# A change to a kernel

A Trainium2 kernel in raw Bass. Each change is traced through the code before it is run; then its result is given, and at the end why.

## The inputs

From the reference program:

~~~python
D_MODEL = 1024
BATCH = 1
SEQ = 512
DEPTH = 2
HEAD_DIM = 64
SSD_WIDTH = D_MODEL // 2
SSD_HEADS = SSD_WIDTH // HEAD_DIM
SSD_GROUPS = 2
SSD_STATE = 128
SSD_CONV = 4
SSD_CHUNK = 128
SSD_CONV_DIM = SSD_WIDTH + 2 * SSD_GROUPS * SSD_STATE
SB_WIDTH = D_MODEL // 4
SB_HEADS = SB_WIDTH // HEAD_DIM
SB_BLOCK = 128
NSA_WIDTH = D_MODEL // 4
NSA_HEADS = NSA_WIDTH // HEAD_DIM
CMP_LEN = 32
CMP_STRIDE = 16
SEL_BLOCK = 64
SEL_TOPK = 16
WINDOW = 512
NSA_QBLOCK = 128
FORCE_SCORE = 1e9
MIX_WIDTH = SSD_WIDTH + SB_WIDTH + NSA_WIDTH
ROT_DIM = HEAD_DIM // 4
ROPE_THETA = 500000.0
PEER_HEADS = 8
N_KEYS = 128
N_EXPERTS = N_KEYS * N_KEYS
PEER_TOPK = 16
PEER_QDIM = 256
PEER_TOKEN_BLOCK = 128
NORM_EPS = 1e-6
IN_SIZES = (SSD_WIDTH, SSD_CONV_DIM, SSD_HEADS, 3 * SB_WIDTH, NSA_WIDTH, 6 * HEAD_DIM, 3 * NSA_HEADS)
IN_DIM = sum(IN_SIZES)
IN_SPLITS = tuple(sum(IN_SIZES[:i + 1]) for i in range(len(IN_SIZES) - 1))
kernel_name = "hybrid_ssd_stickbreak_nsa_peer"
def setup_inputs(seed: int = 0) -> dict:
    key = jax.random.key(seed)
    ks = jax.random.split(key, 24)
    L, D = DEPTH, D_MODEL
    nrm = lambda k, shape, scale: jax.random.normal(k, shape, jnp.float32) * scale
    dt0 = jnp.exp(jax.random.uniform(ks[5], (L, SSD_HEADS), jnp.float32, math.log(1e-3), math.log(1e-1)))
    return {
        "x": nrm(ks[0], (BATCH, SEQ, D), 1.0),
        "norm1_w": 1.0 + nrm(ks[1], (L, D), 0.02),
        "w_in": nrm(ks[2], (L, D, IN_DIM), D ** -0.5),
        "conv_w": nrm(ks[3], (L, SSD_CONV, SSD_CONV_DIM), SSD_CONV ** -0.5),
        "conv_b": nrm(ks[4], (L, SSD_CONV_DIM), 0.02),
        "dt_bias": dt0 + jnp.log(-jnp.expm1(-dt0)),
        "a_log": jnp.log(jax.random.uniform(ks[6], (L, SSD_HEADS), jnp.float32, 1.0, 16.0)),
        "d_skip": 1.0 + nrm(ks[7], (L, SSD_HEADS), 0.02),
        "ssd_norm_w": 1.0 + nrm(ks[8], (L, SSD_WIDTH), 0.02),
        "sb_out_w": 1.0 + nrm(ks[9], (L, SB_WIDTH), 0.02),
        "nsa_q_norm_w": 1.0 + nrm(ks[10], (L, HEAD_DIM), 0.02),
        "nsa_k_norm_w": 1.0 + nrm(ks[11], (L, 3, HEAD_DIM), 0.02),
        "nsa_cmp_pos": nrm(ks[12], (L, 2, CMP_LEN, HEAD_DIM), 0.1),
        "nsa_cmp_w": nrm(ks[13], (L, 2, CMP_LEN * HEAD_DIM, HEAD_DIM), (CMP_LEN * HEAD_DIM) ** -0.5),
        "nsa_out_w": 1.0 + nrm(ks[14], (L, NSA_WIDTH), 0.02),
        "w_out": nrm(ks[15], (L, MIX_WIDTH, D), MIX_WIDTH ** -0.5),
        "norm2_w": 1.0 + nrm(ks[16], (L, D), 0.02),
        "peer_w_q": nrm(ks[17], (L, D, PEER_HEADS * PEER_QDIM), D ** -0.5),
        "peer_sub_keys": nrm(ks[18], (L, 2, N_KEYS, PEER_QDIM // 2), (PEER_QDIM // 2) ** -0.5),
        "peer_u": nrm(ks[19], (L, N_EXPERTS, D), D ** -0.5),
        "peer_v": nrm(ks[20], (L, N_EXPERTS, D), (PEER_HEADS * PEER_TOPK) ** -0.5),
    }
def setup_inputs(seed=0):
    import zlib
    import numpy as np
    out = dict(_drawn_inputs(seed))
    spreads = {}
    factors = {'conv_b': 2.833,
     'd_skip': 6.479,
     'ssd_norm_w': 3.981,
     'sb_out_w': 5.266,
     'nsa_q_norm_w': 5.759,
     'nsa_k_norm_w': 6.968,
     'nsa_out_w': 5.031,
     'norm2_w': 8.0}
    for name, (base, spread) in spreads.items():
        noise = np.random.default_rng([zlib.crc32(name.encode()), seed]).standard_normal(out[name].shape)
        drawn = base * np.exp(spread * noise) if base else spread * noise
        out[name] = __import__('jax').numpy.asarray(drawn.astype(out[name].dtype))
    for name, factor in factors.items():
        out[name] = (out[name] * factor).astype(out[name].dtype)
    return out
~~~

## The kernel

This version passes the check below. Parts that the changes do not touch are left out, as marked.

~~~python
from contextlib import ExitStack
import numpy as np
import concourse.bass as bass
from concourse import mybir
DEPTH, SEQ, D, P = 2, 512, 1024, 128
BLOCKS = SEQ // P
KT = D // P
HD = 64
SSD_W, SSD_H, SSD_N, TAPS = 512, 8, 128, 4
SB_H, NSA_H = 4, 4
CMP_LEN, CMP_STRIDE, CMP_PAD = 32, 16, 32
PEER_H, TOPK, KEYS = 8, 16, 128
EXPERTS = KEYS * KEYS
SLOTS = PEER_H * TOPK
# ... lines 15 to 20 left out
S_XS, S_B, S_C, S_Z, S_SBQ, S_SBK, S_VB, S_NA, S_CMP, S_OUT, S_Q = 0, 2, 3, 4, 6, 7, 8, 10, 12, 13, 17
W_SLOTS = 25
W_RING = 3
GROUPS = [(0, 0, 2), (0, 2, 2), (1, 0, 2), (1, 2, 2)]
# ... lines 25 to 63 stand in the diff
    return out
ROW_OF = placement()
CONST, PARAM = {}, {}
def packed(pieces, table):
    at, parts = 0, []
    for name, piece in pieces.items():
        piece = np.asarray(piece, np.float32)
        table[name] = (at, at + piece.shape[-1])
# ... lines 72 to 74 left out
def constants():
    i = np.arange(P)
    row, col = i[:, None], i[None, :]
    last = np.arange(CMP_PAD) * CMP_STRIDE + CMP_LEN - 1
# ... lines 79 to 186 left out
ORDER = [{name: i for i, (name, *_) in enumerate(p)} for p in PHASES]
assert all(len(o) == len(p) for o, p in zip(ORDER, PHASES))
def slots(n):
    work = np.array([max(cost) + .5 for _, *cost in PHASES[n]])
    lo, route, hi = beside(n)
    at, out = ORDER[n]["r0"], []
    for part, lo, hi in ((work[:at], lo, route), (work[at:], route, hi)):
# ... lines 194 to 203 stand in the diff
            if i < GROUPS_OF_FOUR:
                out += [(f"h{b}.{i}", at), (f"s{b}.{i}", at)]
            if 0 <= i - 1 < GROUPS_OF_FOUR:
                out.append((f"w{b}.{i - 1}", at))
# ... lines 208 to 216 stand in the diff
def trunk(nc, x_dram, const_dram, param_dram, w_dram, u_dram, v_dram, out_dram):
    fp32, u32 = mybir.dt.float32, mybir.dt.uint32
    ALU, ACT, AX = mybir.AluOpType, mybir.ActivationFunctionType, mybir.AxisListType
    V, S, T, G = nc.vector, nc.scalar, nc.tensor, nc.gpsimd
    ctx = ExitStack()
    with ctx:
        def sb(name, shape, dt=fp32):
            return ctx.enter_context(nc.sbuf_tensor(name, shape, dt))
        fixed_consts = CONST["tri"][0]
# ... lines 226 to 228 left out
        def const(name):
            lo, hi = CONST[name]
            return consts[:, lo:hi] if hi <= fixed_consts else part("consts", hi - lo, lo - fixed_consts)
        def param(name):
            lo, hi = PARAM[name]
            return params[:, lo:hi]
        h2, rows = sb("h2", [P, D]), sb("rows", [P, ROWS, D])
        dots, gel, wgt = (sb(n, [P, 2, SLOTS]) for n in ("dots", "gel", "wgt"))
        idx = sb("idx", [P, 2, 2 * SLOTS], u32)
# ... lines 238 to 245 left out
        at = [0]
# ... lines 247 to 257 left out
        def part(name, n, skip=0):
            lo = lo_of[name] + skip
# ... lines 260 to 262 left out
        ident, iota, iota16 = const("ident"), const("iota"), const("iota")[:, 0:TOPK]
# ... lines 264 to 267 left out
        early_X = pairs(part("X", 2 * D))
# ... lines 269 to 275 left out
        first_keyT, weightT = sb("first_keyT", [P, P]), arena[:, 2 * KEYS * P:2 * KEYS * P + P]
# ... lines 277 to 305 left out
        at_r = [0]
# ... lines 307 to 319 left out
        BANKS = 6
        banks = [ctx.enter_context(nc.psum_tensor(f"bank{i}", [P, 512], fp32)) for i in range(BANKS)]
        sems = {}
        def sig(name):
            if name not in sems:
                sems[name] = ctx.enter_context(nc.semaphore(name))
            return sems[name]
        placed, taken, free_in = {}, [0] * BANKS, [-1000] * (BANKS - 1)
        def take(pe, name, done, n=None):
# ... lines 329 to 336 stand in the diff
                pe.wait_ge(sig(f"bank{n}_free"), taken[n])
            taken[n] += 1
            placed[name] = (n, taken[n])
            return banks[n]
        def full(ins, name):
            return ins.then_inc(sig(f"bank{placed[name][0]}_full"), 1)
        def wait_full(eng, name):
            n, count = placed[name]
            eng.wait_ge(sig(f"bank{n}_full"), count)
            return banks[n]
        def freed(ins, name):
            return ins.then_inc(sig(f"bank{placed[name][0]}_free"), 1)
        def wait_freed(eng, name):
            n, count = placed[name]
            eng.wait_ge(sig(f"bank{n}_free"), count)
# ... lines 352 to 357 left out
        class InOrder:
            def __init__(self, eng, name):
                self.eng, self.sem, self.n = eng, sig(name), 0
# ... lines 361 to 364 left out
            def upto(self, n):
                self.eng.wait_ge(self.sem, n)
            def __call__(self, ins):
                self.upto(self.put(ins))
        class Phases:
            def __init__(self, names, slot_of, tracks):
                self.names, self.slot_of = names, slot_of
                self.tracks = [[t, next(t, None)] for t in tracks]
                self.done = 0
            def run(self, count):
                while self.done < count:
                    for track in self.tracks:
                        while track[1] == self.names[self.done]:
                            track[1] = next(track[0], None)
                    self.done += 1
                if count == len(self.names):
                    assert all(at is None for _, at in self.tracks), self.tracks
            def after(self, slot):
                self.run(int((self.slot_of <= slot).sum()))
            def all(self):
# ... lines 385 to 396 stand in the diff
        quarter = [slice(b * 256, (b + 1) * 256) for b in range(4)]
        def wide(n, kb):
            _, f, nb = GROUPS[n]
            return min(nb, f + nb - kb) * P
        def col_of(n, kb):
            return kb // 2 * 512 + kb % 2 * GROUPS[n][2] * P
        def banked(n):
            _, f, nb = GROUPS[n]
            return [[(kb, col_of(n, kb) - col_of(n, lo), wide(n, kb)) for kb in range(lo, min(lo + 2, f + nb))] for lo in range(0, f + nb, 2)]
# ... lines 406 to 415 stand in the diff
            return rows[:, row]
        def wait_rows_used(eng, s):
            if KIND[s] == "u":
                eng.wait_ge(sig("u_used"), NTH_OF_KIND[s] + 1)
            elif BY_VECTOR[NTH_OF_KIND[s]]:
# ... lines 421 to 430 stand in the diff
            l, f, nb = GROUPS[n]
            W = nb * P
# ... lines 433 to 454 left out
            def tokens(name, b, i, done, width=256):
# ... lines 456 to 458 left out
                for k in range(KT):
                    last = T.matmul(out[:, 0:width], HT[:, k, blk[b]], cols(i)[:, k, 0:width], start=(k == 0), stop=(k == KT - 1))
                full(last, f"{n}.{name}")
            def head():
                for b in range(nb):
# ... lines 464 to 471 stand in the diff
                    if j == 0:
                        for b in range(nb):
                            for half in range(2):
                                wait_freed(pe, f"{n}.h{b}{half}")
# ... lines 476 to 483 left out
            def ssd():
# ... lines 485 to 501 left out
                for b in range(nb):
                    for g_ in range(2):
# ... lines 504 to 507 left out
                        for h in range(4):
                            at_h = 8 * b + 4 * g_ + h
# ... lines 510 to 518 left out
                    if f or b:
                        out = take(pe, f"{n}.yo{b}", f"ya{b}")
                        wait_freed(pe, f"{n}.st{b - 1}" if b else f"{n - 1}.st{GROUPS[n - 1][2] - 1}")
# ... lines 522 to 651 left out
            def attention():
                for k in range(8 * nb + 5):
# ... lines 654 to 671 left out
                    if 0 <= k - 5 < 8 * nb:
# ... lines 673 to 677 left out
                        lo = HD * (i // NSA_H)
# ... lines 679 to 682 left out
            def out_():
# ... lines 684 to 696 left out
                for k in range(2 * PEER_H + 2):
                    yield f"r{k}"
                    if k == 0:
                        for b in range(nb):
                            for half in range(2):
                                wait_freed(pe, f"{n}.n{b}{half}")
                    if k < 2 * PEER_H:
                        features("q", k, S_Q + k // 2, f"r{k + 1}")
                    if k >= 2:
                        m = k - 2
                        out = take(pe, f"{n}.sc{m}", f"r{m + 3}")
                        wait_freed(pe, f"{n}.q{m}")
                        for b in range(nb):
                            last = T.matmul(out[:, blk[b]], qT[m % 2][:, blk[b]], param("keys")[:, m % 2 * P:(m % 2 + 1) * P],
# ... lines 711 to 745 stand in the diff
                        for half in range(2):
# ... lines 747 to 763 stand in the diff
                    i = before(t)[0]
                    if at_t == by_tensor[0]:
                        pe.wait_ge(sig("x_done"), b)
                    pe.wait_ge(sig("diag"), i + 1)
                    row = wait_row(pe, s)
                    for half in range(2):
                        at_h = slice(half * 512, (half + 1) * 512)
# ... lines 771 to 780 stand in the diff
            here = slice(f * P, f * P + W)
            def copy(dst, src, **k):
                return S.activation(dst, src, ACT.Copy, **k)
            def squares(dst, src, name, b):
                return S.activation(dst, src, ACT.Square, accum_out=sm["ss" + name][:, b:b + 1])
            def rstd(name, width, hi, lo=0):
                out = sm["rs" + name][:, lo:hi]
                chain(S.activation(out, sm["ss" + name][:, lo:hi], ACT.Ln, scale=1.0 / width, bias=const("eps")))
                return S.activation(out, out, ACT.Exp, scale=-0.5)
            def diagonal(name, b, at_d):
                made(copy(dg[:, at_d + b], ident, scale=sm["rs" + name][:, b:b + 1]), "diag" + name)
            def head():
# ... lines 793 to 800 stand in the diff
                    if l == 0:
                        act.wait_ge(sig(f"x_in{f // 2}"), 16)
# ... lines 803 to 910 left out
            def stick_w():
                for h in range(SB_H):
                    yield f"sw{h}"
                    bank = wait_full(act, f"{n}.so{h}")
                    at_h = SSD_W + h * HD
# ... lines 916 to 938 left out
            def keys():
                for b in range(nb):
                    yield f"ne{b}"
# ... lines 942 to 949 stand in the diff
                yield "ke"
                bank = wait_full(act, f"{n}.kt")
                freed(copy(kbd, bank[:, 0:64]), f"{n}.kt")
# ... lines 953 to 958 left out
            def attention():
                for k in range(2, 8 * nb + 5):
                    yield f"t{k}"
                    if k - 2 < 8 * nb:
# ... lines 963 to 969 left out
                        freed(S.activation(probs[j % 2][:, 0:width], wait_full(act, f"{n}.s{j}")[:, 0:width], ACT.Exp,
# ... lines 971 to 986 left out
            def out_():
# ... lines 988 to 998 left out
                for k in range(1, 2 * PEER_H + 3):
# ... lines 1000 to 1006 left out
                    if k >= 3:
# ... lines 1008 to 1011 left out
                        freed(copy(sc_s[m % 2][:, 0:nb].rearrange("p b k -> p (b k)"), bank[:, 0:W]), f"{n}.sc{m}")
                yield "g1"
# ... lines 1014 to 1035 stand in the diff
                            ins = S.activation(hot[:, t], iota, ACT.Abs, scale=-1.0, bias=first_keyT[:, at_t:at_t + 1])
                        chain(ins)
                        made(S.activation(hot, hot, ACT.Relu, scale=-1.0, bias=1.0), "hot1")
# ... lines 1039 to 1082 stand in the diff
            def tt(out, in0, in1, op=ALU.mult):
                return V.tensor_tensor(out, in0, in1, op)
            def evacuate(name, b, weight):
                for half in range(2):
                    bank = wait_full(dve, f"{n}.{name}{b}{half}")
                    freed(tt(HT[:, 4 * half:4 * half + 4, blk[b]], bank[:].rearrange("p (k t) -> p k t", k=4),
                             over(param(weight)[:, 4 * half:4 * half + 4], P)), f"{n}.{name}{b}{half}")
            def head():
                for b in range(nb):
# ... lines 1092 to 1099 stand in the diff
                    yield f"cv{i}"
                    tap = lambda t: param("conv_w")[:, i * TAPS + t:i * TAPS + t + 1]
                    wait_freed(dve, f"{n}.f{i}")
# ... lines 1103 to 1105 left out
                    for t in range(1, TAPS):
                        ins = V.scalar_tensor_tensor(xbc[:, i, 0:W], xin[:, i, t:t + W], tap(t), xbc[:, i, 0:W], ALU.mult, ALU.add)
# ... lines 1108 to 1113 left out
            def ssd():
# ... lines 1115 to 1147 left out
                for b in range(nb):
# ... lines 1149 to 1158 left out
                    if f or b:
                        bank = wait_full(dve, f"{n}.yo{b}")
                        dve.wait_ge(sig("ed"), nth(n, "ed", 1))
                        chain(tt(y, y, wait_full(dve, f"{n}.yd{b}")[:], ALU.add))
# ... lines 1163 to 1165 left out
                    else:
                        freed(tt(y, wait_full(dve, f"{n}.yd{b}")[:], y, ALU.add), f"{n}.yd{b}")
# ... lines 1168 to 1359 left out
            def route():
                for k in range(4, 23):
                    yield f"r{k}"
                    rows = []
                    m, c, d = k - 4, cand_at(k), cand_at(k - 1)
                    if m < 2 * PEER_H:
                        h, half = divmod(m, 2)
# ... lines 1367 to 1380 left out
                    if m < 2 * PEER_H:
                        h, half = divmod(m, 2)
# ... lines 1383 to 1394 left out
                first, second = picked[:, 0, 0:nb], picked[:, 1, 0:nb]
                chain(V.scalar_tensor_tensor(second, first, float(KEYS), second, ALU.mult, ALU.add))
                made(V.tensor_scalar(idx[:, n % 2, 0:nb * SLOTS], second.rearrange("p b s -> p (b s)"), float(l * EXPERTS), None, ALU.add), "idx")
                yield "g2"
                dve.wait_ge(sig("g_exp"), nth(n, "g_exp", 1))
                some = slice(0, PEER_H * nb)
                by_h = lambda name: sm[name][:, some].rearrange("p (b h) -> p b h", b=nb)
                chain(V.tensor_reduce(by_h("gsum"), g3, AX.X, ALU.add))
                chain(V.reciprocal(sm["grec"][:, some], sm["gsum"][:, some]))
# ... lines 1404 to 1449 stand in the diff
                    if at_s == 0:
                        dve.wait_ge(sig("rs5"), nth(m, "rs5", 1))
                        dve.wait_ge(sig("gate"), nth(m, "gate", 1))
                        dve.wait_ge(sig("n2w_in"), 16 * (GROUPS[m][0] + 1))
# ... lines 1454 to 1457 left out
                    row = wait_row(dve, s)
                    if at_s == 0 and b >= 2:
# ... lines 1460 to 1471 stand in the diff
                if KIND[s] == "v":
                    t, b, at_t = v_slot(s)
                    Xb = x_of(b)
                    if BY_VECTOR[t]:
                        row = wait_row(dve, s)
                        dve.wait_ge(sig("weights"), (b * SLOTS + at_t) // TOPK + 1)
                        if before(t)[1]:
                            dve.wait_ge(sig("v_used_vector"), before(t)[1])
                        made(V.scalar_tensor_tensor(Xb, row, wgt[:, b % 2, at_t:at_t + 1], Xb, ALU.mult, ALU.add), "v_used_vector")
                    if at_t == SLOTS - 1:
# ... lines 1482 to 1491 stand in the diff
            heads = lambda t: t.rearrange("p (h d) -> p h d", d=HD)
            def all_():
# ... lines 1494 to 1502 stand in the diff
                else:
                    made(G.memset(xin[:, :, 0:TAPS - 1], 0.0), "carry")
                if f + nb < BLOCKS:
                    yield "xt0"
                    wait_freed(pool, f"{n}.f7")
                    G.tensor_copy(tail, xin[:, :, W:W + TAPS - 1]).then_inc(sig("tail"), 1)
                    pool.wait_ge(sig("tail"), tails(n))
# ... lines 1510 to 1545 stand in the diff
                        for row in range(at_r, at_r + 2):
# ... lines 1547 to 1562 stand in the diff
            for n, (l, f, nb) in enumerate(GROUPS):
                for i in range(W_SLOTS):
                    at_n = n * W_SLOTS + i
                    if n and i == 0 and l > GROUPS[n - 1][0]:
                        sy.wait_ge(sig("gate"), nth(n, "gate", 0))
                        sy.dma_start(params[:], param_dram[l, :, 0:few]).then_inc(sig("params_in"), 16)
# ... lines 1569 to 1575 stand in the diff
                        sy.dma_start(params[:], param_dram[0, :, 0:few]).then_inc(sig("params_in"), 16)
                    if at_n >= W_RING:
                        m, j = divmod(at_n - W_RING, W_SLOTS)
                        wait_full(sy, f"{m}.{slot_end(GROUPS[m][2])[j]}")
                    sy.dma_start(w_ring[:, at_n % W_RING], w_dram[l, i]).then_inc(sig(f"w_in{at_n % W_RING}"), 16)
# ... lines 1581 to 1588 stand in the diff
            for b in range(BLOCKS):
                sy.wait_ge(sig(f"out{b}"), 16)
        with nc.Block() as block:
            @block.tensor
            def _(pe):
                tensor_program(pe)
            @block.scalar
            def _(act):
                scalar_program(act)
            @block.vector
            def _(dve):
                vector_program(dve)
            @block.gpsimd
            def _(pool):
                pool_program(pool)
            @block.sync
            def _(sy):
# ... lines 1606 to 1620 left out
~~~

## The check

Each version is built for the chip and then run in the instruction-level simulator with its race detector on. The run must end, and the outputs must be finite and agree with the reference within bounds. A version can fail by a data race, a semaphore race, a deadlock, NaN or inf, wrong values, a read of memory that it has not written, or a refusal by the build. The simulator fills memory that was never written with NaN and refuses most reads of bytes that still belong to an earlier tile.

## Change 1, to the kernel above

~~~diff
--- before.py
+++ after.py
@@ -25,39 +25,53 @@
 STEPS = len(GROUPS)
 MOST = 2 * P
 STAGE = 2 * SLOTS
-STAGES = [("u", 0, 1), ("u", 1, None), ("v", 1, 2), ("u", 2, 3), ("u", 3, None), ("v", 3, None)]
-GATHERS = STAGE * len(STAGES)
-DENSE = 2
+DENSE_STEP = 2
+LAG = TOPK + 4
 FOUR, GROUPS_OF_FOUR = 4, P // 4
 ROWS, DIAG_RING = 12, 5
 BESIDE_HOTS, BESIDE_STREAM, STREAM = 10, 6, 3
 EARLY = 40
-DIAG_LEAD, POOL_LAG = 2, 8
+DIAG_LEAD, POOL_LAG = 2, 4
 ALONE = 18
+def gathers():
+    out = []
+    for t in range(DENSE_STEP * STAGE + LAG):
+        out.append(("u", *divmod(t, STAGE), t))
+        if t >= LAG:
+            out.append(("v", *divmod(t - LAG, STAGE), t))
+    out += [("u", *divmod(t, STAGE), t) for t in range(DENSE_STEP * STAGE + LAG, STEPS * STAGE)]
+    return out + [("v", STEPS - 1, r, STEPS * STAGE + r) for r in range(STAGE)]
+GATHER = gathers()
+GATHERS = len(GATHER)
+KIND = [kind for kind, *_ in GATHER]
 def beside(n):
-    at = [e for e, (_, _, m) in enumerate(STAGES) if m == n][0]
-    lo, hi = STAGE * at + (2 if STAGES[at][0] == "u" else 8), STAGE * (at + 1) - 16
-    return lo, lo + (hi - lo) * 58 // 100, hi
-def of_vector(e, r):
-    n = STAGES[e][2]
-    if r < ALONE:
-        return True
-    if n is None:
-        return r % 4 == 3
-    return r % 8 != 0 if STAGE * e + r < beside(n)[1] else r % 3 == 0
-KIND = [STAGES[s // STAGE][0] for s in range(GATHERS)]
+    lo, hi = STAGE * (n - 1) + LAG + 2, STAGE * n - (3 if n <= DENSE_STEP else 14)
+    return lo, lo + (hi - lo) * (54 if n <= DENSE_STEP else 78) // 100, hi
+def of_vector(m, r, slot):
+    if m == STEPS - 1:
+        return r < ALONE or r % 4 == 3
+    n = slot // STAGE + 1
+    lo, route, _ = beside(n)
+    return r % 2 == 1 if lo <= slot < route else r % 16 == 15
 NTH_OF_KIND = [KIND[:s].count(KIND[s]) for s in range(GATHERS)]
-V_SLOTS = [s for s in range(GATHERS) if KIND[s] == "v"]
-BY_VECTOR = [of_vector(s // STAGE, s % STAGE) for s in V_SLOTS]
+BY_VECTOR = [of_vector(m, r, slot) for kind, m, r, slot in GATHER if kind == "v"]
 VECTOR_SUMS = [0, *(int(n) for n in np.cumsum(BY_VECTOR))]
+TIME = [slot - .5 if s + 1 < GATHERS and GATHER[s + 1][3] == slot else slot for s, (*_, slot) in enumerate(GATHER)]
+U_AT, V_AT = ([s for s in range(GATHERS) if KIND[s] == kind] for kind in "uv")
+HEADS = STEPS * STAGE // TOPK
+GELU_AT = {U_AT[TOPK * h + TOPK - 1] + 1: h for h in range(HEADS)}
+WEIGHTS_AT = {U_AT[TOPK * h + TOPK + 1] if h < HEADS - 1 else U_AT[-1] + 2: h for h in range(HEADS)}
+def rows_for(s):
+    kind, m, r, slot = GATHER[s]
+    if slot < DENSE_STEP * STAGE + LAG:
+        return range(6) if kind == "u" else range(6, ROWS)
+    if kind == "v":
+        return range(ROWS)
+    return range(BESIDE_HOTS if m == DENSE_STEP or r < EARLY else BESIDE_STREAM)
 def placement():
     had, uses, out = [None] * ROWS, [0] * ROWS, []
     for s in range(GATHERS):
-        e, r = divmod(s, STAGE)
-        rows = ROWS
-        if STAGES[e][0] == "u":
-            rows = BESIDE_HOTS if STAGES[e][2] is not None or r < EARLY else BESIDE_STREAM
-        row = min(range(rows), key=lambda i: -1 if had[i] is None else had[i])
+        row = min(rows_for(s), key=lambda i: -1 if had[i] is None else had[i])
         uses[row] += 1
         out.append((row, uses[row], had[row]))
         had[row] = s
@@ -194,10 +208,10 @@
         out += list(lo + (np.cumsum(part) - part) / part.sum() * (hi - lo))
     return np.array(out)
 SLOT_OF = [np.arange(len(PHASES[0])) / 100 - 100] + [slots(n) for n in range(1, STEPS)]
-def dense_phases(d):
-    first = STAGE * [e for e, (kind, m, _) in enumerate(STAGES) if kind == "u" and m == 2 * d][0]
+def dense_phases():
+    first = STAGE * DENSE_STEP
     out = []
-    for b, lo, hi in ((0, first + 162, first + STAGE - 4), (1, first + STAGE + 2, first + STAGE + EARLY + 3)):
+    for b, lo, hi in ((0, beside(DENSE_STEP + 1)[1] + 3, first + STAGE - 2), (1, first + STAGE + 2, first + STAGE + EARLY + 3)):
         out += [(f"x{b}", lo), (f"xt{b}", lo), (f"xe{b}", lo)]
         for i in range(GROUPS_OF_FOUR + 2):
             at = lo + 1 + (hi - lo - 1) * i / (GROUPS_OF_FOUR + 2)
@@ -208,9 +222,9 @@
     lo, hi = first + STAGE + EARLY + 4, first + 2 * STAGE + 4
     out += [(f"d{j}", lo + (hi - lo) * j / (KEYS // 2)) for j in range(KEYS // 2)]
     return out + [("xa", hi + 1)]
-DENSE_PHASES = [dense_phases(d) for d in range(DENSE)]
-DENSE_SLOT = [np.array([at for _, at in p]) for p in DENSE_PHASES]
-DENSE_ORDER = [{name: i for i, (name, _) in enumerate(p)} for p in DENSE_PHASES]
+DENSE_PHASES = dense_phases()
+DENSE_SLOT = np.array([at for _, at in DENSE_PHASES])
+DENSE_ORDER = {name: i for i, (name, _) in enumerate(DENSE_PHASES)}
 PER = dict(carry=1, conv=8, xbc=8, dtp=1, dt_log=1, dtA=1, acs=1, ed=1, sb_ln=4, softplus=4, sqq=1, rsq=1, sqc=1, rsc=1, roped=1, sgate=1,
            cmp_z=1, k2=1, cmp_e=1, cmp_p=1, rs5=1, top=16, g_sub=1, g_exp=1, gate=1, idx=1)
 PER_BLOCK = dict(diag1=1, x_dt=1, x_dec=1, xskip=1, y=1, diag2=1, diag3=1, diag4=1, diag5=1, row_max=8, att_o=8, nsa_y=1, h2=1)
@@ -329,8 +343,8 @@
             if n is None:
                 n = free_in.index(min(free_in))
                 run = name.split(".")[0]
-                if run[0] == "d":
-                    free_in[n] = DENSE_SLOT[int(run[1:])][DENSE_ORDER[int(run[1:])][done]]
+                if run == "dense":
+                    free_in[n] = DENSE_SLOT[DENSE_ORDER[done]]
                 else:
                     free_in[n] = SLOT_OF[int(run)][ORDER[int(run)][done]]
             if taken[n]:
@@ -385,12 +399,24 @@
                 self.run(len(self.names))
         def trunk_run(n, tracks):
             return Phases([name for name, *_ in PHASES[n]], SLOT_OF[n], tracks)
-        def dense_run(d, tracks):
-            return Phases([name for name, _ in DENSE_PHASES[d]], DENSE_SLOT[d], tracks)
-        def starts(s):
-            e, r = divmod(s, STAGE)
-            n = STAGES[e][2] if r == 0 else None
-            return n, STAGES[e][1] // 2 if n is not None and STAGES[e][0] == "u" else None
+        def dense_run(tracks):
+            return Phases([name for name, _ in DENSE_PHASES], DENSE_SLOT, tracks)
+        class Beside:
+            def __init__(self, trunk_tracks, dense_track):
+                self.trunk_tracks, self.dense_track, self.runs = trunk_tracks, dense_track, []
+                trunk_run(0, trunk_tracks(0)).all()
+            def starts(self, s):
+                kind, m, r, _ = GATHER[s]
+                if kind == "u" and r == 0 and m + 1 < STEPS:
+                    self.runs.append(trunk_run(m + 1, self.trunk_tracks(m + 1)))
+                    if m == DENSE_STEP and self.dense_track:
+                        self.runs.append(dense_run([self.dense_track()]))
+            def after(self, time):
+                for run in self.runs:
+                    run.after(time)
+            def all(self):
+                for run in self.runs:
+                    run.all()
         def over(scalars, n):
             return scalars.unsqueeze(len(scalars.shape)).to_broadcast([*scalars.shape, n])
         blk = [slice(b * P, (b + 1) * P) for b in range(BLOCKS)]
@@ -406,10 +432,10 @@
         def before(v):
             return v - VECTOR_SUMS[v], VECTOR_SUMS[v]
         def u_slot(s):
-            return NTH_OF_KIND[s], *divmod(NTH_OF_KIND[s], SLOTS)
+            _, m, r, _ = GATHER[s]
+            return NTH_OF_KIND[s], 2 * m + r // SLOTS, r % SLOTS
         def v_slot(s):
-            t = NTH_OF_KIND[s]
-            return t, 2 * STAGES[s // STAGE][1] + t % STAGE // SLOTS, t % SLOTS
+            return u_slot(s)
         def wait_row(eng, s):
             row, use, _ = ROW_OF[s]
             eng.wait_ge(sig(f"row_in{row}"), 16 * use)
@@ -421,10 +447,8 @@
                 eng.wait_ge(sig("v_used_vector"), before(NTH_OF_KIND[s])[1] + 1)
             else:
                 eng.wait_ge(sig("v_used"), before(NTH_OF_KIND[s])[0] + 1)
-        def stream_use(d, j):
-            return d * len(range(j % STREAM, KEYS // 2, STREAM)) + j // STREAM + 1
-        def wait_down(eng, d, pairs_of_rows):
-            eng.wait_ge(sig("down"), d * (KEYS // 2) + pairs_of_rows)
+        def wait_down(eng, pairs_of_rows):
+            eng.wait_ge(sig("down"), pairs_of_rows)
         def tails(n):
             return sum(f + nb < BLOCKS for _, f, nb in GROUPS[:n + 1])
         def tensor_tracks(pe, n):
@@ -464,8 +488,7 @@
                     yield f"n1t{b}"
                     if n == 0 and b == 0:
                         pe.wait_ge(sig("consts_in"), 16)
-                    if f == 0 and b == 0:
-                        pe.wait_ge(sig("more_consts_in"), 16 * (l + 1))
+                        pe.wait_ge(sig("more_consts_in"), 16)
                     turned("h", b, x_of(f + b), lambda k: ("diag1", 0), "n1e")
                 for j, (what, *at_u) in enumerate(units(nb)):
                     yield f"u{j}"
@@ -711,35 +734,33 @@
                                             start=True, stop=True)
                         full(last, f"{n}.sc{m}")
             return [head(), ssd(), stick_z(), stick_r(), stick_o(), keys(), compressed(), attention(), out_()]
-        def tensor_dense(pe, d):
-            m = 2 * d
+        def tensor_dense(pe):
             for b in range(2):
                 yield f"xt{b}"
-                out = take(pe, f"d{d}.x{b}", f"xe{b}")
-                pe.wait_ge(sig("weights"), PEER_H * (2 * m + b + 1))
-                pe.wait_ge(sig("decoded"), 2 * d + b + 1)
+                out = take(pe, f"dense.x{b}", f"xe{b}")
+                pe.wait_ge(sig("weights"), PEER_H * (2 * DENSE_STEP + b + 1))
+                pe.wait_ge(sig("decoded"), b + 1)
                 for i in range(2):
                     T.transpose(out[:, blk[i]], keys_of[:, i], ident)
-                full(T.transpose(out[:, blk[2]], wgt[:, b], ident), f"d{d}.x{b}")
+                full(T.transpose(out[:, blk[2]], wgt[:, b], ident), f"dense.x{b}")
                 for i in range(GROUPS_OF_FOUR):
                     yield f"s{b}.{i}"
-                    at_g = (2 * d + b) * GROUPS_OF_FOUR + i
-                    out = take(pe, f"d{d}.s{b}.{i}", f"w{b}.{i}")
+                    at_g = b * GROUPS_OF_FOUR + i
+                    out = take(pe, f"dense.s{b}.{i}", f"w{b}.{i}")
                     pe.wait_ge(sig("hot1"), at_g + 1)
                     pe.wait_ge(sig("hot2"), at_g + 1)
                     for t in range(FOUR):
                         last = T.matmul(out[:, blk[t]], hots[i % 2][:, 0, t], hots[i % 2][:, 1, t], start=True, stop=True)
-                    full(last, f"d{d}.s{b}.{i}")
+                    full(last, f"dense.s{b}.{i}")
             for j in range(KEYS // 2):
                 yield f"d{j}"
                 if j == 0:
-                    outs = [take(pe, f"d{d}.a{half}", "xa") for half in range(2)]
+                    outs = [take(pe, f"dense.a{half}", "xa") for half in range(2)]
                     sums = [[acc[:, 0:512], acc[:, 512:1024]], outs]
                     for b in range(2):
-                        wait_freed(pe, f"d{d}.s{b}.{GROUPS_OF_FOUR - 1}")
-                    if d:
-                        pe.wait_ge(sig("x_done"), 2 * m)
-                pe.wait_ge(sig(f"stream{j % STREAM}"), 16 * stream_use(d, j))
+                        wait_freed(pe, f"dense.s{b}.{GROUPS_OF_FOUR - 1}")
+                    pe.wait_ge(sig("x_done"), 2 * DENSE_STEP)
+                pe.wait_ge(sig(f"stream{j % STREAM}"), 16 * (j // STREAM + 1))
                 for i in range(2):
                     key, row = 2 * j + i, rows[:, BESIDE_STREAM + 2 * (j % STREAM) + i]
                     for b in (1, 0):
@@ -747,17 +768,12 @@
                             last = T.matmul(sums[b][half][:, 0:512], gates[b][:, key], row[:, 512 * half:512 * half + 512],
                                             start=(key == 0), stop=(key == KEYS - 1))
                             if key == KEYS - 1 and b:
-                                full(last, f"d{d}.a{half}")
+                                full(last, f"dense.a{half}")
                 made(last, "down")
         def tensor_program(pe):
-            trunk_run(0, tensor_tracks(pe, 0)).all()
-            run = spread = None
+            beside_them = Beside(lambda n: tensor_tracks(pe, n), lambda: tensor_dense(pe))
             for s in range(GATHERS):
-                n, d = starts(s)
-                if n is not None:
-                    run = trunk_run(n, tensor_tracks(pe, n))
-                if d is not None:
-                    spread = dense_run(d, [tensor_dense(pe, d)])
+                beside_them.starts(s)
                 if KIND[s] == "v" and not BY_VECTOR[NTH_OF_KIND[s]]:
                     t, b, at_t = v_slot(s)
                     by_tensor = [q for q in range(SLOTS) if not BY_VECTOR[t - at_t + q]]
@@ -771,10 +787,8 @@
                         last = T.matmul(acc[:, at_h], diag[:, i % DIAG_RING], row[:, at_h],
                                         start=(at_t == by_tensor[0]), stop=(at_t == by_tensor[-1]))
                     made(last, "v_used")
-                run.after(s)
-                spread.after(s)
-            run.all()
-            spread.all()
+                beside_them.after(TIME[s])
+            beside_them.all()
         def scalar_tracks(act, n, chain):
             l, f, nb = GROUPS[n]
             W = nb * P
@@ -793,8 +807,7 @@
                 yield "n1a"
                 if n == 0:
                     act.wait_ge(sig("consts_in"), 16)
-                if f == 0:
-                    act.wait_ge(sig("more_consts_in"), 16 * (l + 1))
+                    act.wait_ge(sig("more_consts_in"), 16)
                 if l:
                     act.wait_ge(sig("x_done"), f + nb)
                 for b in range(nb):
@@ -942,8 +955,8 @@
                     bank = wait_full(act, f"{n}.nt{b}")
                     copy(nqT[:, :, blk[b]], bank[:, 0:256].rearrange("p (a t) -> p a t", a=2), scale=SCALE)
                     freed(copy(nkT[:, :, blk[f + b]], bank[:, 256:512].rearrange("p (a t) -> p a t", a=2)), f"{n}.nt{b}")
-                if f == 0:
-                    act.wait_ge(sig("cache_zero"), l + 1)
+                if n == 0:
+                    act.wait_ge(sig("cache_zero"), 1)
                 bank = wait_full(act, f"{n}.kc")
                 freed(copy(kcvcT[:, here], bank[:, 0:W]), f"{n}.kc")
             def compressed():
@@ -1014,22 +1027,22 @@
                 act.wait_ge(sig("g_sub"), nth(n, "g_sub", 1))
                 made(S.activation(g[:, n % 2, 0:nb * SLOTS], g[:, n % 2, 0:nb * SLOTS], ACT.Exp), "g_exp")
             return [head(), conv(), ssd(), stick_l(), stick_e(), stick_w(), norms(), keys(), compressed(), attention(), attended(), out_()]
-        def scalar_dense(act, d, chain):
-            n = 2 * d + 1
+        def scalar_dense(act, chain):
+            n = DENSE_STEP + 1
             for b in range(2):
                 yield f"xe{b}"
-                bank = wait_full(act, f"d{d}.x{b}")
-                if d or b:
-                    act.wait_ge(sig("hot2"), (2 * d + b) * GROUPS_OF_FOUR)
+                bank = wait_full(act, f"dense.x{b}")
+                if b:
+                    act.wait_ge(sig("hot2"), b * GROUPS_OF_FOUR)
                 S.activation(first_keyT[:], bank[:, 0:P], ACT.Copy)
                 S.activation(second_keyT[b], bank[:, P:2 * P], ACT.Copy)
-                freed(S.activation(weightT, bank[:, 2 * P:3 * P], ACT.Copy), f"d{d}.x{b}")
-                wait_freed(act, f"d{d}.x{b}")
+                freed(S.activation(weightT, bank[:, 2 * P:3 * P], ACT.Copy), f"dense.x{b}")
+                wait_freed(act, f"dense.x{b}")
                 for i in range(GROUPS_OF_FOUR + 1):
                     if i < GROUPS_OF_FOUR:
                         yield f"h{b}.{i}"
                         if i >= 2:
-                            wait_full(act, f"d{d}.s{b}.{i - 2}")
+                            wait_full(act, f"dense.s{b}.{i - 2}")
                         hot = hots[i % 2][:, 0]
                         for t in range(FOUR):
                             at_t = FOUR * i + t
@@ -1039,44 +1052,40 @@
                     if i:
                         yield f"w{b}.{i - 1}"
                         if i == 1 and b == 0:
-                            act.wait_ge(sig("spilled"), 16 * (d + 1))
+                            act.wait_ge(sig("spilled"), 16)
                             wait_freed(act, f"{n}.n11")
                         if i == 1 and b == 1:
                             act.wait_ge(sig("gate"), nth(n, "gate", 1))
-                        bank = wait_full(act, f"d{d}.s{b}.{i - 1}")
+                        bank = wait_full(act, f"dense.s{b}.{i - 1}")
                         four = slice(FOUR * (i - 1), FOUR * i)
                         freed(S.activation(gates[b][:, :, four].rearrange("p i t -> p t i"), bank[:].rearrange("p (t i) -> p t i", t=FOUR), ACT.Copy),
-                              f"d{d}.s{b}.{i - 1}")
+                              f"dense.s{b}.{i - 1}")
         def scalar_program(act):
             chain = InOrder(act, "scalar_chain")
-            trunk_run(0, scalar_tracks(act, 0, chain)).all()
-            run = spread = None
+            beside_them = Beside(lambda n: scalar_tracks(act, n, chain), lambda: scalar_dense(act, chain))
             for s in range(GATHERS):
-                n, d = starts(s)
-                if n is not None:
-                    run = trunk_run(n, scalar_tracks(act, n, chain))
-                if d is not None:
-                    spread = dense_run(d, [scalar_dense(act, d, chain)])
-                if s % TOPK == 0 and s and KIND[s - 1] == "u":
-                    u, b, at_s = u_slot(s - TOPK)
+                beside_them.starts(s)
+                if s in GELU_AT:
+                    u, b, at_s = u_slot(U_AT[TOPK * GELU_AT[s]])
                     act.wait_ge(sig("u_used"), u + TOPK)
                     if b >= 2:
                         act.wait_ge(sig("weights"), u // TOPK + 1 - 2 * PEER_H)
                     made(S.activation(gel[:, b % 2, at_s:at_s + TOPK], dots[:, b % 2, at_s:at_s + TOPK], ACT.Gelu), "gelu")
-                ahead = s + DIAG_LEAD
-                for v in (range(s, ahead + 1) if s % STAGE == 0 else (ahead,)):
-                    if v < GATHERS and v // STAGE == s // STAGE and KIND[v] == "v" and not BY_VECTOR[NTH_OF_KIND[v]]:
-                        t, b, at_t = v_slot(v)
+                if KIND[s] == "v":
+                    first = NTH_OF_KIND[s] if GATHER[s][1:3] in ((0, 0), (STEPS - 1, 0)) else NTH_OF_KIND[s] + DIAG_LEAD
+                    for t in range(first, min(NTH_OF_KIND[s] + DIAG_LEAD + 1, len(V_AT))):
+                        if BY_VECTOR[t] or GATHER[V_AT[t]][1] // (STEPS - 1) > GATHER[s][1] // (STEPS - 1):
+                            continue
+                        _, b, at_t = v_slot(V_AT[t])
                         i = before(t)[0]
                         act.wait_ge(sig("weights"), (b * SLOTS + at_t) // TOPK + 1)
-                        wait_down(act, b // 4, KEYS // 2)
+                        if b // 2 == STEPS - 1:
+                            wait_down(act, KEYS // 2)
                         if i >= DIAG_RING:
                             act.wait_ge(sig("v_used"), i - DIAG_RING + 1)
                         made(S.activation(diag[:, i % DIAG_RING], ident, ACT.Copy, scale=wgt[:, b % 2, at_t:at_t + 1]), "diag")
-                run.after(s)
-                spread.after(s)
-            run.all()
-            spread.all()
+                beside_them.after(TIME[s])
+            beside_them.all()
         def vector_tracks(dve, n, chain):
             l, f, nb = GROUPS[n]
             W = nb * P
@@ -1092,8 +1101,7 @@
                     yield f"n1e{b}"
                     if b == 0:
                         dve.wait_ge(sig("params_in"), 16 * (l + 1))
-                        if f == 0:
-                            dve.wait_ge(sig("more_consts_in"), 16 * (l + 1))
+                        dve.wait_ge(sig("more_consts_in"), 16)
                     evacuate("h", b, "n1w")
             def conv():
                 for i in range(KT):
@@ -1404,46 +1412,40 @@
                 made(tt(g3, g3, over(by_h("grec"), TOPK)), "gate")
             return [head(), conv(), ssd(), stick(), keys(), compressed(), attention(), attended(), out_(), route()]
         vector_picks = [0] * 3
-        def vector_dense(dve, d, chain):
-            m = 2 * d
+        def vector_dense(dve, chain):
             for b in range(2):
                 yield f"x{b}"
                 if b:
-                    wait_full(dve, f"d{d}.s0.{GROUPS_OF_FOUR - 1}")
-                chosen = idx[:, m % 2, b * SLOTS:(b + 1) * SLOTS]
+                    wait_full(dve, f"dense.s0.{GROUPS_OF_FOUR - 1}")
+                chosen = idx[:, DENSE_STEP % 2, b * SLOTS:(b + 1) * SLOTS]
                 V.tensor_scalar(keys_int[:, 0], chosen, 7, KEYS - 1, ALU.logical_shift_right, ALU.bitwise_and)
                 chain(V.tensor_scalar(keys_int[:, 1], chosen, KEYS - 1, None, ALU.bitwise_and))
                 made(V.tensor_copy(keys_of, keys_int), "decoded")
                 for i in range(GROUPS_OF_FOUR):
                     yield f"h{b}.{i}"
                     if i == 0:
-                        wait_freed(dve, f"d{d}.x{b}")
+                        wait_freed(dve, f"dense.x{b}")
                     if i >= 2:
-                        wait_full(dve, f"d{d}.s{b}.{i - 2}")
+                        wait_full(dve, f"dense.s{b}.{i - 2}")
                     for t in range(FOUR):
                         at_t = FOUR * i + t
                         ins = V.tensor_scalar(hots[i % 2][:, 1, t], iota, second_keyT[b][:, at_t:at_t + 1], weightT[:, at_t:at_t + 1],
                                               ALU.is_equal, ALU.mult)
                     made(ins, "hot2")
             yield "xa"
-            dve.wait_ge(sig("x_back"), 16 * (d + 1))
-            wait_down(dve, d, KEYS // 2)
+            dve.wait_ge(sig("x_back"), 16)
+            wait_down(dve, KEYS // 2)
             halves = [slice(512 * half, 512 * half + 512) for half in range(2)]
             for half, at_h in enumerate(halves):
-                bank = wait_full(dve, f"d{d}.a{half}")
-                freed(V.tensor_tensor(early_X[:, 1, at_h], bank[:], early_X[:, 1, at_h], ALU.add), f"d{d}.a{half}")
+                bank = wait_full(dve, f"dense.a{half}")
+                freed(V.tensor_tensor(early_X[:, 1, at_h], bank[:], early_X[:, 1, at_h], ALU.add), f"dense.a{half}")
             for at_h in halves:
                 made(V.tensor_tensor(early_X[:, 0, at_h], acc[:, at_h], early_X[:, 0, at_h], ALU.add), "x_done")
         def vector_program(dve):
             chain = InOrder(dve, "vector_chain")
-            trunk_run(0, vector_tracks(dve, 0, chain)).all()
-            run = spread = None
+            beside_them = Beside(lambda n: vector_tracks(dve, n, chain), lambda: vector_dense(dve, chain))
             for s in range(GATHERS):
-                n, d = starts(s)
-                if n is not None:
-                    run = trunk_run(n, vector_tracks(dve, n, chain))
-                if d is not None:
-                    spread = dense_run(d, [vector_dense(dve, d, chain)])
+                beside_them.starts(s)
                 if KIND[s] == "u":
                     u, b, at_s = u_slot(s)
                     m = b // 2
@@ -1460,12 +1462,12 @@
                         dve.wait_ge(sig("gelu"), (b - 1) * PEER_H)
                     made(V.tensor_tensor_reduce(out=row, in0=row, in1=h2[:], scale=1.0, scalar=0.0, op0=ALU.mult,
                                                 op1=ALU.add, accum_out=dots[:, b % 2, at_s:at_s + 1]), "u_used")
-                if s % TOPK == 1 and s > TOPK and KIND[s - 2] == "u":
-                    u, b, at_s = u_slot(s - 1 - TOPK)
+                if s in WEIGHTS_AT:
+                    u, b, at_s = u_slot(U_AT[TOPK * WEIGHTS_AT[s]])
                     m = b // 2
                     dve.wait_ge(sig("gelu"), u // TOPK + 1)
-                    if at_s == 0 and m % 2:
-                        wait_full(dve, f"d{m // 2}.x{b % 2}")
+                    if at_s == 0 and m == DENSE_STEP + 1:
+                        wait_full(dve, f"dense.x{b % 2}")
                     at_g = u % STAGE
                     made(V.tensor_tensor(wgt[:, b % 2, at_s:at_s + TOPK], gel[:, b % 2, at_s:at_s + TOPK],
                                          g[:, m % 2, at_g:at_g + TOPK], ALU.mult), "weights")
@@ -1482,10 +1484,8 @@
                         dve.wait_ge(sig("v_used"), before(t + 1)[0])
                         dve.wait_ge(sig("v_used_vector"), before(t + 1)[1])
                         made(V.tensor_tensor(Xb, acc[:], Xb, ALU.add), "x_done")
-                run.after(s)
-                spread.after(s)
-            run.all()
-            spread.all()
+                beside_them.after(TIME[s])
+            beside_them.all()
         def pool_tracks(pool, n, chain):
             l, f, nb = GROUPS[n]
             W = nb * P
@@ -1494,9 +1494,6 @@
                 yield "n1b"
                 if n == 0:
                     pool.wait_ge(sig("consts_in"), 16)
-                if l and not f:
-                    pool.wait_ge(sig("x_done"), BLOCKS * l - 2)
-                if not f:
                     made(G.memset(kcvcT, 0.0), "cache_zero")
                 if f:
                     made(G.tensor_copy(xin[:, :, 0:TAPS - 1], tail), "carry")
@@ -1510,36 +1507,30 @@
             return [all_()]
         def pool_program(pool):
             chain = InOrder(pool, "pool_chain")
-            trunk_run(0, pool_tracks(pool, 0, chain)).all()
-            run = None
+            beside_them = Beside(lambda n: pool_tracks(pool, n, chain), None)
             for s in range(GATHERS):
-                n, _ = starts(s)
-                if n is not None:
-                    run = trunk_run(n, pool_tracks(pool, n, chain))
-                e, r = divmod(s, STAGE)
-                kind, m, beside_n = STAGES[e]
+                beside_them.starts(s)
+                kind, m, r, _ = GATHER[s]
                 if r == 0 and kind == "u":
                     pool.wait_ge(sig("idx"), m + 1)
                 row, use, had = ROW_OF[s]
                 if had is not None:
                     wait_rows_used(pool, had)
-                if kind == "v" and row >= BESIDE_STREAM and (had is None or had // STAGE < e):
-                    wait_down(pool, m // 2, KEYS // 2 - STREAM + (row - BESIDE_STREAM) // 2 + 1)
+                if kind == "v" and m == STEPS - 1 and row >= BESIDE_STREAM and (had is None or GATHER[had][1:3] < (m, 0) or KIND[had] == "u"):
+                    wait_down(pool, KEYS // 2 - STREAM + (row - BESIDE_STREAM) // 2 + 1)
                 pool.indirect_dma_start(
                     out=rows[:, row, :], out_offset=None, in_=u_dram if kind == "u" else v_dram,
                     in_offset=bass.IndirectOffsetOnAxis(ap=idx[:, m % 2, r:r + 1], axis=0),
                 ).then_inc(sig(f"row_in{row}"), 16)
-                if beside_n is not None:
-                    run.after(s - POOL_LAG)
-                    if r == STAGE - 1:
-                        run.all()
+                beside_them.after(TIME[s] - POOL_LAG)
+            beside_them.all()
         def sync_program(sy):
             xb = x_dram.rearrange("o (b p) d -> (o p) b d", p=P)
             ob = out_dram.rearrange("o (b p) d -> (o p) b d", p=P)
             more = part("consts", sizes["consts"])
-            def stream(d):
+            def stream():
                 table = v_dram.rearrange("(l i j) d -> l i (j d)", l=DEPTH, i=KEYS)
-                last_of = {row: s for s, (row, _, _) in enumerate(ROW_OF) if STAGES[s // STAGE] == ("u", 2 * d + 1, None)}
+                last_of = {row: s for s, (row, _, _) in enumerate(ROW_OF) if GATHER[s][:2] == ("u", DENSE_STEP + 1)}
                 for j in range(KEYS // 2):
                     at_r = BESIDE_STREAM + 2 * (j % STREAM)
                     if j < STREAM:
@@ -1547,16 +1538,14 @@
                             if row in last_of:
                                 wait_rows_used(sy, last_of[row])
                         if at_r + 2 > BESIDE_HOTS:
-                            wait_full(sy, f"d{d}.s1.{GROUPS_OF_FOUR - 2}")
-                            wait_full(sy, f"d{d}.s1.{GROUPS_OF_FOUR - 1}")
+                            wait_full(sy, f"dense.s1.{GROUPS_OF_FOUR - 2}")
+                            wait_full(sy, f"dense.s1.{GROUPS_OF_FOUR - 1}")
                     else:
-                        wait_down(sy, d, j - STREAM + 1)
-                    sy.dma_start(rows[:, at_r:at_r + 2], table[d, :, 2 * j * D:2 * (j + 1) * D].rearrange("i (j d) -> i j d", j=2)
+                        wait_down(sy, j - STREAM + 1)
+                    sy.dma_start(rows[:, at_r:at_r + 2], table[GROUPS[DENSE_STEP][0], :, 2 * j * D:2 * (j + 1) * D].rearrange("i (j d) -> i j d", j=2)
                                  ).then_inc(sig(f"stream{j % STREAM}"), 16)
                     if j == STREAM + 10:
                         sy.dma_start(early_X, ob[:, 0:2]).then_inc(sig("x_back"), 16)
-                        if d == 0:
-                            sy.dma_start(more, const_dram[:, fixed_consts:]).then_inc(sig("more_consts_in"), 16)
             sy.dma_start(early_X, xb[:, 0:2]).then_inc(sig("x_in0"), 16)
             sy.dma_start(consts[:], const_dram[:, 0:fixed_consts]).then_inc(sig("consts_in"), 16)
             sy.dma_start(more, const_dram[:, fixed_consts:]).then_inc(sig("more_consts_in"), 16)
@@ -1569,7 +1558,7 @@
                     if n and i == 22 and l > GROUPS[n - 1][0]:
                         sy.wait_ge(sig("h2"), nth(n, "h2", 0))
                         sy.dma_start(n2w_wide[:], param_dram[l, :, few:]).then_inc(sig("n2w_in"), 16)
-                    if n % 2 and i == 20:
+                    if n == DENSE_STEP + 1 and i == 20:
                         sy.wait_ge(sig("h2"), 2 * n)
                         sy.dma_start(ob[:, 0:2], early_X).then_inc(sig("spilled"), 16)
                     if n == 0 and i == 1:
@@ -1581,8 +1570,7 @@
                     if n == 0 and i == 8:
                         sy.dma_start(n2w_wide[:], param_dram[0, :, few:]).then_inc(sig("n2w_in"), 16)
                         sy.dma_start(later_X[:], xb[:, 2:4]).then_inc(sig("x_in1"), 16)
-                if n % 2:
-                    stream(n // 2)
+            stream()
             for b in range(BLOCKS):
                 sy.wait_ge(sig("x_done"), BLOCKS * (DEPTH - 1) + max(b + 1, 2))
                 sy.dma_start(ob[:, b], x_of(b)).then_inc(sig(f"out{b}"), 16)
~~~

### Trace

1. Hunks in order.
- Constants: `GATHER` replaces `STAGES`. `LAG` = 20, `POOL_LAG` 8 to 4. `beside` and `of_vector` change; `TIME`, `GELU_AT`, `WEIGHTS_AT` and `rows_for` are new (`rows`, `row_in*`).
- `dense_phases`: one run, for step 2.
- `take`: name prefix `dense`. `Beside` drives the runs. `u_slot`, `v_slot` and `wait_down` change.
- PE, scalar and vector: `more_consts_in` is awaited at a fixed 16; the dense parts lose `d`; diag emission changes.
- Pool: `kcvcT` is zeroed once, and the row waits are rewritten.
- Sync: one spill, one stream, no constant reload.

2. Gather list. `t` runs 0..531, giving u of steps 0, 1 and 20 rows of step 2; v starts at t=20 and ends at t=531 with (1,255). Then u runs 532..1023 and v of step 3 runs 1024..1279. The total is 1024+512+256 = 1792. Step 2 has no v, which `table[GROUPS[2][0]]` = layer 1 replaces. Layer 0 now gathers all its v rows. The sum is complete.

3. Is a weight ready before its v? Head h reads u 16h..16h+15. Gelu sits at `U_AT[16h+15]+1`, weights at `U_AT[16h+17]`, the first v at slot 16h+20, and its diag two v earlier, at 16h+18. For h=0 these are 16, 17, 20, and the (0,0) case emits t=0,1,2. For h=63 gelu is at v (3,0) and weights at (3,1), while that head is used from r=240. Every reader also has `wait_ge(sig("weights"), ...)`.

4. Does the lead skip or duplicate a diag? Steps 0 to 1 continue: v (0,255) emits index 257. At (1,254) and (1,255) the targets 512 and 513 belong to step 3, since 3//3 > 1//3, so they are skipped; (3,0) emits 512..514. The order stays ascending, and the ring wait `i - DIAG_RING + 1` asks for a tensor sum at least three v behind the current one. No cycle arises.

5. Is `wgt[:, b % 2]` overwritten early? Block 2 starts at u 273; block 0's last v is slot 147, where vector waits for all `v_used`, whose matmuls waited for the diags. Block 4 starts at 529, after block 2's end at 403. Block 5 starts at 657, after 531. Blocks 6 and 7 wait for `dense.x0` and `dense.x1`, at u 785 and 913; those transposes are at 708 and 770. `dense.x1` needs 48 heads; head 47 is at u 769.

6. `idx` and `g`. Trunk 2 spans 278..509 with its route from 278 + 231*54//100 = 402. It writes parity 0 after step 0's v ended at 275. Trunk 3 spans 534..754 with its route from 534+171 = 705, and writes parity 1 after 531. Vector has by then passed the sums that consumed those rows, so their offset reads are over. Pool's `wait_ge(sig("idx"), m + 1)` at u r=0 precedes each v of that step.

7. X and `x_done`. Trunk 2 needs count 2 (slot 275 < 278) and trunk 3 needs 4 (531 < 534). Block 1's h2 is taken at slot 128 and its v sums start at 148. `acc` passes between blocks by `wait_ge(sig("x_done"), b)`. Dense waits for 4 and raises it to 6 at 1029; the first tensor v of block 6 is r=18, slot 1042, and waits for 6.

8. Does `rs5` of the next trunk trample the value a late h2 needs? Block 1's h2 falls 106/124 of the way (85%) through trunk 1's first part; before the change it fell at 126/138 (91%). Block 3 in trunk 2 also has 106/124, and block 5 has 106/171. The exact `rs5` phase is left out, but the changed placement leaves more room in trunk 1.

9. Rows. Below slot 532, u has rows 0..5 and v rows 6..11; each reuse waits for its `had`, six of its own kind back. Step-2 u and the first 40 of step 3 use 0..9, the rest 0..5. Hot matrices need rows 10 and 11 by the limits; their buffer declaration is left out. PE reaches `dense.x0` after all earlier v matmuls and waits for `decoded` from vector, so scalar's hot writes follow both readers. Stream rows wait on `last_of`; those past row 10 wait on `dense.s1.30` and `.31`.

10. Step 3's v rows after the stream. Rows 6..9 have `had` of kind u, and rows 10, 11 have `had` in step 1: all satisfy the condition and wait for down 62..64. The first v gathers may wait for 64; `d63` is at 1024.6, and PE issues it without needing any vector-handled v (r<18). Scalar's own wait for 64 comes only with r=18. No loop.

11. Could Pool deadlock? Its printed phases are `n1b` and `xt0`. A phase at p is issued by slot p+5 at most, whose rows need uses of slot p-1 or earlier, which the other engines perform before phase p. The removed `run.all()` at a stage's end matters only for late Pool phases, and none is printed. `beside_them.all()` finishes the tracks.

12. Does the dense start at 708, three slots into the route, overwrite live arena? The `weightT` copy itself has no `n11` wait. It waits for `dense.x0` full, and PE issues that after phase `r0` at 705, where it did `wait_freed(pe, f"{n}.n{b}{half}")`. Gates wait for `spilled` and `n11`. The second block's gates wait for `gate`. Which route buffers share the arena is left out; before the change gate writes also overlapped most of the route.

13. Spill. Sync at n=3, i=20 waits for h2 = 6 (slot 640), having waited only for weight slot 16's use by i=19, before the route. Scalar's need at about 711 can be met. `x_back` at j=13 follows `wait_down` 11, i.e. 22 keys consumed.

14. Removed constants reload and cache clear. Dense now runs once, after the last trunk's pre-route work, so the upper constants are not destroyed between layers. `kcvcT` is not rezeroed for layer 1: future columns in trunk 2 hold finite layer-0 values. Do they enter the output? The reader is left out; those windows end past the queries and the causal mask should remove them. The Trainium skill does not say anything on it. No NaN source arises, and the `cache_zero` wait at n=0 matches its single increment.

15. Semaphores and banks. `more_consts_in` gets one 16 and all waits ask 16. `decoded`, `hot1`, `hot2`, `spilled`, `x_back` and `stream*` counts all match d=0. `free_in` uses `DENSE_SLOT` for names `dense.*`, and PE, scalar and vector advance trunk then dense with the same `TIME`, so bank order agrees.

16. Weighing. No certain fault appears. The riskiest new access is the early dense write into the arena beside the compressed route, closed by PE's `wait_freed` on the `n` banks before `dense.x0`; next is the stale `kcvcT`. The forecast is a pass, with the unseen arena layout and mask as the residual risk.

Verdict before the run: it passes the check (chance of passing: 77 in 100).

### Result

The version passed the check. It also gave the right result on a Trainium2 chip.

## Why change 1 passed

A near version deadlocked:

~~~text
DeadlockException: Deadlock detected!
simulate(): machine quiescent with 21 timeline(s) still parked — deadlock:
  Core 0: PE waits for ACT, ACT waits for SP, SP waits for PE.
  Core 0: PE is stuck at I-5556 (Matmult, kernel.py:703): bank3_free (Sem110) is 110 and must be >= 111. ACT I-10597 (Activation, kernel.py:797) would add 1, but comes 3 instructions after I-10593, where ACT is stuck; 22 more instructions would add to it.
  Core 0: ACT is stuck at I-10593 (EventSemaphore, just before kernel.py:1061): spilled (Sem177) is 0 and must be >= 16. SP I-27549 (DMACopy, kernel.py:1563) would add 16, but comes 4 instructions after I-27541, where SP is stuck.
[cut]
~~~

From that version to this one:

~~~diff
--- before.py
+++ after.py
@@ -212,5 +212,5 @@
     first = STAGE * DENSE_STEP
     out = []
-    for b, lo, hi in ((0, first + 162, first + STAGE - 4), (1, first + STAGE + 2, first + STAGE + EARLY + 3)):
+    for b, lo, hi in ((0, beside(DENSE_STEP + 1)[1] + 3, first + STAGE - 2), (1, first + STAGE + 2, first + STAGE + EARLY + 3)):
         out += [(f"x{b}", lo), (f"xt{b}", lo), (f"xe{b}", lo)]
         for i in range(GROUPS_OF_FOUR + 2):
~~~

The easiest break is the wait before the first dense gate write: `act.wait_ge(sig("spilled"), 16)`. Sync queues that spill at `n == DENSE_STEP + 1 and i == 20`. By then its ring has waited, at `i` = 19, for PE's use of weight slot 16, the last one before `S_Q` = 17. Slot 16 belongs to trunk 3's output projection, which precedes the route.

The wait at `w0.0` must therefore be issued after the pre-route work of PE and ACT, that projection included. For trunk 3, `beside` gives 534, 705, 754. `beside(DENSE_STEP + 1)[1] + 3` puts `x0` at 708 and `w0.0` at about 710.7, both past the route's start.

The near version used `first + 162`, which is 674, with `w0.0` at about 677.6. ACT then parked on `spilled` before the pre-route work that PE needed from it. PE lacked a `bank3_free` increment that comes after ACT's parked wait, and SP waited for PE before its spill DMA. SP's wait is likely a weight ring wait, since the message does not print it.

The old kernel was safe with the same 162: its `first` was 0 and 768 for its two dense runs, so they began at 162 and 930, after route starts of 140 and 908. The deciding rule, in-order streams forming a wait cycle, comes from the code and the message.

The trace in hindsight. The forecast was right. Step 13 decided it: besides h2 = 6, the spill needs only slot 16's use "before the route", and scalar asks at about 711. It did not test an earlier dense start, and step 16 ranked the arena and `kcvcT` above this cycle.

Step 4 is false in "(3,0) emits 512..514". `ALONE` = 18 makes those three `BY_VECTOR`, so the `continue` skips them and no diag is emitted.

Step 9 (hot matrices), step 12 (arena layout) and step 14 (causal mask over a `kcvcT` not rezeroed) rested on left-out lines. The passing runs show no harm from them in this version and prove none of the three guesses.

To carry over. When background work is moved in a static schedule, recompute its first slot against the phases that must be issued before each wait it contains, following the chain through the DMA issuer's weight ring. A fixed offset such as 162 must be recomputed when the phase boundaries it relied on move.
